# A change to a kernel

A Trainium2 kernel in raw Bass. Each change is traced through the code before it is run; then its result is given, and at the end why.

## The inputs

From the reference program:

~~~python
D_MODEL = 1024
BATCH = 1
SEQ = 256
DEPTH = 2
N_EVEN = (DEPTH + 1) // 2
N_ODD = DEPTH // 2
NORM_EPS = 1e-6
HEAD_DIM = 64
ROPE_DIM = HEAD_DIM // 4
ROPE_THETA = 500000.0
MASK_NEG = -1e30
RWKV_HEADS = 8
RWKV_WIDTH = RWKV_HEADS * HEAD_DIM
RWKV_DECAY_RANK = 32
RWKV_A_RANK = 32
RWKV_GATE_RANK = 96
RWKV_GN_EPS = 64e-5
RWKV_COLS = 3 * RWKV_WIDTH + RWKV_DECAY_RANK + RWKV_A_RANK + RWKV_GATE_RANK
RWKV_SPLITS = [RWKV_WIDTH, 2 * RWKV_WIDTH, 3 * RWKV_WIDTH, 3 * RWKV_WIDTH + RWKV_DECAY_RANK, 3 * RWKV_WIDTH + RWKV_DECAY_RANK + RWKV_A_RANK]
NSA_Q_HEADS = 8
NSA_KV_HEADS = 2
NSA_GROUP = NSA_Q_HEADS // NSA_KV_HEADS
NSA_WIDTH = NSA_Q_HEADS * HEAD_DIM
NSA_KV_WIDTH = NSA_KV_HEADS * HEAD_DIM
NSA_COLS = NSA_WIDTH + 6 * NSA_KV_WIDTH + 3 * NSA_Q_HEADS
NSA_SPLITS = [NSA_WIDTH + i * NSA_KV_WIDTH for i in range(7)]
CMP_BLOCK = 32
CMP_STRIDE = 16
CMP_HIDDEN = 2 * HEAD_DIM
SLC_BLOCK = 64
SLC_TOPN = 16
SLC_Q_CHUNK = 64
WINDOW = 512
WIN_BLOCK = 128
~~~

The reference program's inputs, by name, type and shape:

~~~text
x: float32 [1, 256, 1024]
norm_mix: float32 [2, 1024]
norm_ffn: float32 [2, 1024]
norm_final: float32 [1024]
hyb_w_in: float32 [1, 1024, 3000]
hyb_w_out: float32 [1, 1024, 1024]
rwkv_mu: float32 [1, 1696]
rwkv_w0: float32 [1, 512]
rwkv_w_up: float32 [1, 32, 512]
rwkv_a0: float32 [1, 512]
rwkv_a_up: float32 [1, 32, 512]
rwkv_g_up: float32 [1, 96, 512]
rwkv_k_k: float32 [1, 512]
rwkv_k_a: float32 [1, 512]
rwkv_r_k: float32 [1, 8, 64]
rwkv_gn_w: float32 [1, 512]
rwkv_gn_b: float32 [1, 512]
nsa_pe_k: float32 [1, 32, 64]
nsa_w1_k: float32 [1, 2048, 128]
nsa_b1_k: float32 [1, 128]
nsa_w2_k: float32 [1, 128, 64]
nsa_pe_v: float32 [1, 32, 64]
nsa_w1_v: float32 [1, 2048, 128]
nsa_b1_v: float32 [1, 128]
nsa_w2_v: float32 [1, 128, 64]
ssm_w_in: float32 [1, 1024, 5152]
ssm_conv_w: float32 [1, 4, 3072]
ssm_conv_b: float32 [1, 3072]
ssm_dt_bias: float32 [1, 32]
ssm_a_log: float32 [1, 32]
ssm_d: float32 [1, 32]
ssm_norm_w: float32 [1, 2048]
ssm_w_out: float32 [1, 2048, 1024]
moe_wg: float32 [2, 1024, 4]
moe_bg: float32 [2, 4]
moe_we: float32 [2, 1024, 32]
moe_be: float32 [2, 32]
moe_w_gate: float32 [2, 32, 1024, 512]
moe_w_up: float32 [2, 32, 1024, 512]
moe_w_down: float32 [2, 32, 512, 1024]
~~~

## The kernel

This version passes the check below. Parts that the changes do not touch are left out, as marked.

~~~python
import math
import numpy as np
import concourse.bass as bass
from concourse import mybir
from contextlib import ExitStack
F32 = mybir.dt.float32
F32R = mybir.dt.float32r
U32 = mybir.dt.uint32
I32 = mybir.dt.int32
ALU = mybir.AluOpType
ACT = mybir.ActivationFunctionType
AX = mybir.AxisListType
P = 128
D = 1024
SEQ = 256
HALVES = SEQ // P
KD = D // P
BANK = 512
# ... lines 19 to 32 left out
MH = 32
# ... lines 34 to 36 left out
SSM_COLS = DI + XBC + MH
NXT = XBC // P
EXPERTS, EG, EPG, FH = 32, 4, 8, 512
CAP, CAP_S = 64, 32
# ... lines 41 to 47 stand in the diff
OVER_RING = 2
FIRST_KEY = 16384.0
def columns(spec):
    at, out = 0, {}
    for name, n in spec:
        out[name] = (at, n)
        at += n
    return out, at
CHK = 64
# ... lines 57 to 67 stand in the diff
                       ("rb0", 1), ("rb1", 1)])
ROWS, NROWS = columns([("mix0", D), ("ffn0", D), ("mix1", D), ("ffn1", D), ("final", D), ("gn_w", RW),
                       ("gn_b", RW), ("dt_bias", MH), ("a_log", MH)])
def shape_tables():
    c = np.zeros((P, NCONST), np.float32)
    def put(name, v):
        at, n = CONST[name]
# ... lines 75 to 90 left out
    put("slots", np.tile(np.arange(P) % CAP, (P, 1)))
    put("slots_s", np.tile(np.arange(P) % CAP_S, (P, 1)))
    e = np.arange(EXPERTS)
    put("key", np.tile(np.maximum(FIXED - e, 0) * FIRST_KEY - e, (P, 1)))
    put("scankeep", np.tile((np.arange(SEQ) % CHK != 0), (P, 1)))
# ... lines 96 to 112 left out
        self.key, self.n, self.new = key, 0, new
    def one(self, mark=None):
        self.n += 1
        if mark is not None:
            assert mark not in self.new, mark
            self.new[mark] = (self.key, self.n)
        return 1
def build(nc, a, known, new):
    ctx = ExitStack()
    sem = lambda name: ctx.enter_context(nc.semaphore(name))
    pe_done, act_done, dve_done, pool_done = sem("pe_done"), sem("act_done"), sem("dve_done"), sem("pool_done")
    sems = {"pe": pe_done, "act": act_done, "dve": dve_done, "pool": pool_done}
    E = {k: Count(k, new) for k in sems}
    PE, AC, DV, PO = E["pe"], E["act"], E["dve"], E["pool"]
    def at(*mark):
        who, n = known.get(mark, ("pe", 1))
# ... lines 129 to 142 stand in the diff
    def row_src(name):
        o, n = ROWS[name]
        return a["rows"][0:1, o:o + n].to_broadcast([P, n])
    turn = {"n": {}, "at": {}, "last": [None] * 8}
    def take(pe, *job, pool=tuple(range(8))):
        n = turn["n"].get(pool, 0)
        turn["n"][pool] = n + 1
        b = pool[n % len(pool)]
        if turn["last"][b] is not None:
            pe.wait_ge(*at("read", *turn["last"][b]))
        turn["last"][b] = job
        new[("bank",) + job] = ("pe", b)
        return bank[b]
    def bank_of(*job):
        return bank[known.get(("bank",) + job, ("pe", 0))[1]]
    def rep(ap, n, axis=1):
        ap = ap.unsqueeze(axis)
        shape = list(ap.shape)
        shape[axis] = n
# ... lines 162 to 179 stand in the diff
                act_done, AC.one(("std", tag, t)))
    def norm_dve(dve, tag, std, rstd, hg, turns=True):
# ... lines 182 to 188 stand in the diff
            dve.wait_ge(dve_done, DV.n)
            if turns:
                nc.vector.tensor_scalar(diag[:, t, :], C("ident"), rstd[:, t:t + 1], None, ALU.mult).then_inc(
                    dve_done, DV.one(("u", tag, t)))
            else:
                nc.vector.tensor_scalar(hg[:, t, :], hg[:, t, :], rstd[:, t:t + 1], None, ALU.mult).then_inc(
                    dve_done, DV.one(("u", tag, t)))
    def turn_pe(pe, tag, hg, tiles, pool=tuple(range(8))):
        for t in range(HALVES):
            pe.wait_ge(*at("u", tag, t))
            for q in range(tiles // 4):
                b = take(pe, "turn", tag, t, q, pool=pool)
                for k in range(4):
                    i = nc.tensor.matmul(b[:, k * P:(k + 1) * P], hg[:, t, (4 * q + k) * P:(4 * q + k + 1) * P],
                                         diag[:, t, :], start=True, stop=True)
                i.then_inc(pe_done, PE.one(("turn", tag, t, q)))
    def turn_act(act, tag, dst, tiles):
        for t in range(HALVES):
            for q in range(tiles // 4):
                act.wait_ge(*at("turn", tag, t, q))
                nc.scalar.copy(dst[:, 4 * q:4 * q + 4, t * P:(t + 1) * P],
                               bank_of("turn", tag, t, q)[:, :].rearrange("p (k t) -> p k t", k=4)).then_inc(
                    act_done, AC.one(("read", "turn", tag, t, q)))
    s_ld = {n: sem("ld_" + n) for n in ("x", "small", "gain", "w0", "w1", "w2", "par", "nsaw", "wj", "out", "rw", "ident")}
# ... lines 213 to 215 left out
    def load(eng, name, dst, src):
        loads[name] += 16
        eng.dma_start(dst, src).then_inc(s_ld[name], 16)
    def load_gain(sp, tag):
        n = NORMS.index(tag)
        if n:
            sp.wait_ge(*at("hg", NORMS[n - 1], 1))
        load(sp, "gain", gain[:, :], row_src(tag))
    def load_router(sp, layer):
        load(sp, "rw", rw[:, :, :], a["router"][layer].rearrange("(k p) n -> p k n", p=P))
    class Area:
        def __init__(self, at):
            self.at = at
        def __call__(self, name, shape, dt=F32):
            lo = self.at
            self.at = lo + 32 * (-(-4 * math.prod(shape[1:]) // 32))
            assert self.at <= AREA_END, name
            return nc.alloc_sbuf_tensor_at(name, shape, dt, offset=lo)
# ... lines 234 to 246 stand in the diff
    count, caps = moe("count", [P, EXPERTS]), moe("caps", [P, EXPERTS])
    over = moe("over", [P, 4])
# ... lines 249 to 268 stand in the diff
    raw_main = [sem(f"m_raw{c}") for c in range(NSLOT)]
    raw_over = [[sem(f"o{layer}_raw{c}") for c in range(OVER_RING * CHUNKS)] for layer in range(2)]
    moe_srcs = [[a[n][layer].rearrange("e (p k) f -> e p (k f)", p=P) for n in ("moe_w_gate", "moe_w_up", "moe_w_down")]
                for layer in range(2)]
    def load_chunk(sp, layer, e, c, slot, landed):
        src, half = (moe_srcs[layer][c % 2], c // 2) if c < 4 else (moe_srcs[layer][2], c - 4)
        sp.dma_start(raw[:, slot, :], src[bass.ds(e, 1), :, half * DC:(half + 1) * DC].rearrange(
            "e p n -> p (e n)")).then_inc(landed, 16)
    def load_matrix(sp, layer, e, m, slot, landed):
        sp.dma_start(raw[:, slot:slot + 2, :].rearrange("p s n -> p (s n)"),
                     moe_srcs[layer][m][bass.ds(e, 1), :, :].rearrange("e p n -> p (e n)")).then_inc(landed, 16)
# ... lines 280 to 302 left out
    def main_piece(layer, s, c):
        n = unit_of(s, c)
        landed, count = LANDED[layer, n]
        return n % NSLOT, raw_main[landed], count
    hyb = Area(AREA)
# ... lines 308 to 328 left out
    ss, std, rstd = (hyb(n, [P, HALVES]) for n in ("ss", "std", "rstd"))
# ... lines 330 to 342 left out
    hyb_carried = hyb.slots()
# ... lines 344 to 346 left out
    uT = hyb("uT", [P, KD, SEQ])
    qk = hyb("qk", [P, HALVES, 2 * HEADS, HD])
    bon = hyb("bon", [P, HALVES, HEADS])
    st8 = hyb("st8", [P, HALVES, HEADS])
    hyb_half = hyb.slots()
# ... lines 352 to 357 stand in the diff
    w1 = front[:, :].rearrange("p (l m) -> p l m", m=P)
    ar = front[:, 0:2 * D].rearrange("p (c x s) -> p c x s", c=4, x=2)
    vt = front[:, 2 * D:3 * D].rearrange("p (t d) -> p t d", t=HALVES)
    kt = front[:, 3 * D:4 * D].rearrange("p (t d) -> p t d", t=HALVES)
# ... lines 362 to 364 left out
    akr, xr_, wu = (ring_[:, 2 * D * i:2 * D * (i + 1)].rearrange("p (n x s) -> p n x s", n=SL, x=2) for i in range(3))
# ... lines 366 to 375 left out
    S = dd[:, :, :].rearrange("p j (c s) -> p j c s", c=4)
# ... lines 377 to 394 left out
    LAST = LEVELS[-1]
# ... lines 396 to 398 left out
    at64 = lambda q: slice(CHK * q, CHK * q + CHK)
    head = lambda e, c: slice((2 * c + e) * HD, (2 * c + e + 1) * HD)
    chunk = lambda t, q: slice(t * P + CHK * q, t * P + CHK * (q + 1))
    tok = lambda t: slice(t * P, (t + 1) * P)
    with nc.Block(name="hyb", no_gpsimd_drain=True) as block:
        @block.sync
        def _(sp):
# ... lines 406 to 412 stand in the diff
            load(sp, "par", par[0:W_RANK, 0:RW], a["rwkv_w_up"][0])
            load(sp, "par", par[W_RANK:W_RANK + A_RANK, 0:RW], a["rwkv_a_up"][0])
            load(sp, "par", par[0:G_RANK, RW:2 * RW], a["rwkv_g_up"][0])
            load(sp, "par", gn_w, row_src("gn_w"))
            load(sp, "par", gn_b, row_src("gn_b"))
            for x, n in enumerate("kv"):
                load(sp, "nsaw", w2[:, x, :], a["nsa_w2_" + n][0])
                load(sp, "nsaw", pe_[HD * x:HD * x + HD, :], a["pe_" + n])
            load_router(sp, 0)
            load_gain(sp, "ffn0")
            sp.wait_ge(*at("turn", "mix0", 1, 1))
# ... lines 424 to 442 left out
        def _(dve):
            V = nc.vector
            def go(ins, *mark):
                ins.then_inc(dve_done, DV.one(mark or None))
# ... lines 447 to 505 left out
            def compressed_out(t):
# ... lines 507 to 510 left out
                did(V.tensor_tensor(mixn[:, t, :], mixn[:, t, :], otmp[:, :], ALU.add), "cmpout", t)
# ... lines 512 to 514 left out
            nc.vector.memset(eps_n[:, 3:4], 0.0)
            nc.vector.memset(z[:, :, 0:1], 0.0)
            nc.vector.memset(zlo[:, :, 0:1], 0.0).then_inc(dve_done, DV.one(("consts",)))
# ... lines 518 to 524 stand in the diff
            dve.wait_ge(*at("read", "nsa", 1, 1))
            trig = [rep(C(n).rearrange("p (t d) -> p t d", t=HALVES), 2 * HEADS, 2) for n in ("cos", "sin")]
            rope(qk[:, :, :, :], *trig,
                 [rp[:, i].rearrange("p t (n d) -> p t n d", d=ROPE_HALF) for i in range(4)], "rope")
            dve.wait_ge(s_ld["nsaw"], 16 * 6)
# ... lines 530 to 554 left out
                go(V.tensor_tensor_scan(cum[:, c, :], C("scankeep"), dcy[:, c, :], 0.0, ALU.mult, ALU.add))
# ... lines 556 to 572 left out
            for e in range(2):
                dve.wait_ge(*at("sc", e))
                for t in range(HALVES):
                    go(V.scalar_tensor_tensor(out=pc[:, e, t], in0=bank_of("sc", e)[
                        :, 4 * NCMP * t:4 * NCMP * (t + 1)].rearrange("p (m c) -> p m c", m=4), scalar=SCALE,
                        in1=rep(cpen[:, t, :], 4), op0=ALU.mult, op1=ALU.add), *(("read", "sc", e) if t else ()))
# ... lines 579 to 617 left out
            go(V.tensor_tensor(tri, tri, rep(C("ident64"), SL), ALU.add), "tri0")
# ... lines 619 to 629 left out
            go(V.tensor_tensor(triT, triT, rep(C("ident64"), SL), ALU.add), "triT0")
# ... lines 631 to 699 left out
                    go(V.tensor_tensor(mt[:, j - 1], both[:, :, 1, :], rep(C("ident64"), 4), ALU.add), "mt", j)
# ... lines 701 to 707 left out
                did(V.tensor_tensor(S[:, j + 1], gs[:, j - 1], rep(scl[:, :, j], HD, 2), ALU.mult), "S", j + 1)
# ... lines 709 to 716 left out
            for t in range(HALVES):
                rows = slice(0, P) if t else slice(CHK, P)
# ... lines 719 to 742 left out
        def _(act):
# ... lines 744 to 746 left out
            act.wait_ge(s_ld["x"], 16)
            A.copy(junk[:, 0:1], h[:, 0, 0:1]).then_inc(act_done, AC.one())
# ... lines 749 to 756 left out
            def exps(i):
                t, br, g = UNITS[i]
                act.wait_ge(*at("nmx", i))
                for n in range(GQ):
                    s = pr[:, i % 2, n, 0:P * (t + 1)]
                    o = 2 * (n % 2) + n // 2
                    A.activation(s, s, ACT.Exp, bias=nmx[:, i, n:n + 1], accum_out=den[:, i, o:o + 1]).then_inc(
# ... lines 764 to 855 left out
            def products_read(l):
                for g in range(2):
# ... lines 858 to 860 left out
                    A.copy(prod[:, HEADS * g:HEADS * g + HEADS, :],
                           bank_of("prod", l, g)[:, :].rearrange("p (c s) -> p c s", s=CHK)).then_inc(
# ... lines 863 to 922 left out
        def _(pe):
            T = nc.tensor
            left, right = (0, 1, 2, 3), (4, 5, 6, 7)
            ident = C("ident")
            def weights(g):
                pe.wait_ge(s_ld[f"w{g % 2}"], 16 * (g // 2 + 1))
# ... lines 929 to 936 left out
            def by_channels(g, kind, j):
                w = weights(g)
                b = take(pe, "feat", kind, j, pool=left)
                for c in range(2):
                    for k in range(KD):
                        i = T.matmul(b[:, c * SEQ:(c + 1) * SEQ], w[:, k, (2 * j + c) * P:(2 * j + c + 1) * P],
                                     uT[:, k, :], start=(k == 0), stop=(k == KD - 1))
# ... lines 944 to 946 left out
            def turned(job, cols, pool):
                b = take(pe, *job, pool=pool)
                for n, x in enumerate(cols):
                    i = T.transpose(b[:, n * P:(n + 1) * P], x, ident)
# ... lines 951 to 957 stand in the diff
            by_tokens(1, 512)
            new[("group", 1)] = ("pe", PE.n)
# ... lines 960 to 962 left out
            for x, (o, m) in enumerate(LO):
                b = take(pe, "lo", x, pool=left)
                for k in range(KD):
# ... lines 966 to 1057 left out
            for t in range(HALVES):
                for m in range(4):
                    for e in range(2):
                        i = T.matmul(bs[e][:, (4 * t + m) * NCMP:(4 * t + m + 1) * NCMP], qT[at64(e), m, tok(t)],
                                     kcT[at64(e), m // 2, :], start=True, stop=True)
                        if t and m == 3:
                            i.then_inc(pe_done, PE.one(("sc", e)))
# ... lines 1065 to 1190 left out
            for t in range(HALVES):
                pe.wait_ge(*at("read", "dTT", LAST, t))
# ... lines 1193 to 1276 left out
            pe.wait_ge(s_ld["w2"], 32)
# ... lines 1278 to 1282 left out
            pe.wait_ge(s_ld["wj"], 64)
            for t in range(HALVES):
# ... lines 1285 to 1287 left out
                for c in range(2):
                    for k in range(4):
                        i = T.matmul(js[t][c][:, :], srcr[:, k, tok(t)], wo_r[k][:, c * BANK:(c + 1) * BANK],
                                     start=False, stop=(k == 3))
# ... lines 1292 to 1297 stand in the diff
    TURNS = (BIG - FIXED) // 2
    MAIN_PLAN = "L" * (FIXED // 2) + "SL" * TURNS + "S" * ((EXPERTS - BIG) // 2 - TURNS)
    OVER_PLAN = "L" * (OVER // 2)
# ... lines 1301 to 1306 left out
    main_pass = Pass("m")
    over_pass = [Pass("o0"), Pass("o1")]
    def experts(layer, then):
        tag = f"ffn{layer}"
        new[("h", tag, 0)] = new[("h", tag, 1)] = ("dve", DV.n)
# ... lines 1312 to 1318 stand in the diff
        def router_act(act):
            S = nc.scalar
            norm_act(act, tag, junk_, ss_, std_)
            warm_table(act, ACT.Exp)
            turn_act(act, tag, uT_, KD)
            act.wait_ge(*at("logits", tag))
            S.activation(lgT[:, :], bank_of("logits", tag)[:, 0:SEQ], ACT.Identity, bias=FT(f"rb{layer}")).then_inc(
                act_done, AC.one(("read", "logits", tag)))
            act.wait_ge(*at("de", tag))
            for t in range(HALVES):
                S.activation(gex[:, t, :], bank_of("folded", tag)[:, t * LG:t * LG + EG], ACT.Exp, bias=ngm[:, t:t + 1],
                             accum_out=gsum[:, t:t + 1]).then_inc(act_done, AC.one())
            S.activation(de[:, :], de[:, :], ACT.Exp).then_inc(act_done, AC.one(("rexp", tag)))
# ... lines 1332 to 1357 stand in the diff
        def router_dve(dve):
            V = nc.vector
            def go(ins, *mark):
                ins.then_inc(dve_done, DV.one(mark or None))
            def did(ins, *mark):
# ... lines 1363 to 1368 stand in the diff
            dve.wait_ge(*at("folded", tag))
            lg = bank_of("folded", tag)[:, 0:HALVES * LG].rearrange("p (t c) -> p t c", t=HALVES)
# ... lines 1371 to 1400 left out
            dve.wait_ge(*at("rank", tag))
            did(V.tensor_copy(rank[:, :, :], bank_of("rank", tag)[:, 0:HALVES * EXPERTS].rearrange(
                "p (t e) -> p t e", t=HALVES)), "read", "rank", tag)
        def weights_dve(dve):
            V = nc.vector
            def go(ins):
                ins.then_inc(dve_done, DV.one())
# ... lines 1408 to 1413 left out
        def counts_dve(dve):
# ... lines 1415 to 1418 left out
            dve.wait_ge(*at("count", tag))
            counted = bank_of("count", tag)[:, 0:EXPERTS]
            did(V.scalar_tensor_tensor(out=key[:, 0, :], in0=counted, scalar=float(EXPERTS), in1=C("key"), op0=ALU.mult,
                                       op1=ALU.add))
# ... lines 1423 to 1431 left out
        def main_sync(sp, ps, b0, first, last):
# ... lines 1433 to 1435 left out
            for n in range(first, last):
# ... lines 1437 to 1439 left out
                elif n % CHUNKS == 0:
                    if s == FIXED:
                        sp.wait_ge(ps.s["order"], layer + 1)
                    e = ordered_expert(sp, seq, s)
                if whole(n):
                    if n % 2 == 0:
                        sp.wait_ge(ps.s["used"], max(freed(n), freed(n + 1)))
                        load_matrix(sp, layer, e, n % CHUNKS // 2, n % NSLOT, raw_main[n % NSLOT])
                else:
                    sp.wait_ge(ps.s["used"], freed(n))
                    load_chunk(sp, layer, e, c, n % NSLOT, raw_main[n % NSLOT])
        def over_sync(sp, ps, b0, tau):
            for s in range(OVER):
# ... lines 1453 to 1455 left out
                for c in range(CHUNKS):
                    if s >= OVER_RING:
                        sp.wait_ge(ps.s["used"], USES * (b0 + s - OVER_RING) + FREED[c])
                    slot = over_slot(s, c)
                    load_chunk(sp, layer, e, c, slot, raw_over[layer][slot - OVER_SLOT])
            sp.wait_ge(ps.s["used"], USES * (b0 + OVER))
            sp.sem_inc(ps.s["ring"], 1)
        def act_pass(act, ps, b0, p0, plan):
            S = ps.s
            def evict_x(half, gathered, taken, t, small):
                act.wait_ge(S[gathered], p0 + t + 1)
                dst, n = (xg_s, CAP_S) if small else (xg, CAP)
                nc.scalar.copy(dst[:, :, 4 * half:4 * half + 4, :].rearrange("p x k s -> p k x s"),
                               bank[SIDE_BANK][:, 0:8 * n].rearrange("p (k x s) -> p k x s", k=4, x=2)).then_inc(
# ... lines 1470 to 1472 left out
            def run(t):
                small, next_small, first, last = pair_of(plan, t)
                n, to = (CAP_S, sg_s) if small else (CAP, sg[:, :, :])
                for odd in range(2):
                    e = t * 2 + odd
                    act.wait_ge(S["used"], USES * (b0 + e) + 2)
                    nc.scalar.copy(gus[:, :, :], bank[GU_BANK][:, :].rearrange("p (q j) -> p j q", j=4)).then_inc(
                        S["gus"], 1)
                    act.wait_ge(S["turned"], b0 + e + 1)
# ... lines 1482 to 1488 left out
        def dve_pass(dve, ps, b0, p0, plan, table, s0, sorts, rank):
# ... lines 1490 to 1494 left out
            def select(ids, small):
                to, slots = (sel_s, C("slots_s")[:, 0:CAP_S]) if small else (sel, C("slots")[:, 0:CAP])
# ... lines 1497 to 1504 left out
                        i = V.tensor_scalar(selw[:, t, x, :], C("slots_s") if small else C("slots"),
                                            rank[:, t, bass.ds(ids[x], 1)], comb[:, t, bass.ds(ids[x], 1)],
                                            ALU.is_equal, ALU.mult)
                i.then_inc(S["selw"], 1)
            def sort():
# ... lines 1510 to 1524 left out
                dve.wait_ge(S["order"], layer + 1)
# ... lines 1526 to 1534 left out
                dve.wait_ge(S["tiles"], layer + 1)
# ... lines 1536 to 1544 left out
            def run(t):
                small, next_small, first, last = pair_of(plan, t)
                n, gated, out = (CAP_S, sg_s, aT_s) if small else (CAP, sg[:, :, :], aT[:, :, :])
                for odd in range(2):
                    e = t * 2 + odd
                    dve.wait_ge(S["silu"], b0 + e + 1)
                    V.tensor_tensor(out, bank[TURN_BANK][:, 0:8 * n].rearrange("p (j x) -> p j x", j=4)[:, :, n:2 * n],
                                    gated, ALU.mult).then_inc(S["act"], 1)
                    if not odd:
                        dve.wait_ge(S["misc"], p0 + t + 1)
                        V.tensor_copy(selT[:, :, :], bank[SIDE_BANK][:, :].rearrange("p (x t) -> p x t", x=2)).then_inc(
                            S["pt"], 1)
                        if not last:
                            ids = [ordered_expert(dve, table, s0 + t * 2 + 2 + x) for x in range(2)]
                            dve.wait_ge(S["gb"], p0 + t + 1)
                            select(ids, next_small)
                            weigh(ids, next_small)
                    dve.wait_ge(S["used"], USES * (b0 + e + 1))
                    V.tensor_copy(ys[:, :], bank[Y_BANK][:, :]).then_inc(S["y"], 1)
            for t in range(len(plan)):
                run(t)
        def pe_pass(pe, ps, b0, p0, plan, piece, opens, closes):
            S = ps.s
            T = nc.tensor
            def gather(half, done, small):
# ... lines 1570 to 1574 left out
                i.then_inc(S[done], 1)
# ... lines 1576 to 1581 left out
            def misc(t):
# ... lines 1583 to 1588 left out
                i.then_inc(S["misc"], 1)
            def project(odd, t, at_piece):
                for k in range(KD):
# ... lines 1592 to 1599 left out
                    if k % 4 == 3:
                        i.then_inc(S["used"], 1)
            def project_s(odd, t, at_piece):
                if not odd:
                    pe.wait_ge(S["xb"], p0 + t + 1)
                for half in range(2):
# ... lines 1606 to 1616 left out
                    i.then_inc(S["used"], 1)
# ... lines 1618 to 1625 left out
            def down(at_piece):
                for c in (4, 5):
# ... lines 1628 to 1635 left out
                    i.then_inc(S["used"], 1)
            def down_s(at_piece):
                for half in range(2):
                    slot, landed, count_ = at_piece(4 + half)
                    pe.wait_ge(landed, count_)
                    for n in range(2):
                        for jj in range(2):
                            c = 2 * n + jj
                            i = T.matmul(bank[Y_BANK][CAP_S * c:CAP_S * c + CAP_S, :], aT_s[:, 2 * half + jj, :],
# ... lines 1645 to 1655 stand in the diff
            gather_a(0, plan[0] == "S")
            gather_b(0, plan[0] == "S")
            def run(t):
                small, next_small, first, last = pair_of(plan, t)
                pe.wait_ge(S["xa"], p0 + t + 1)
                for odd in range(2):
                    e = t * 2 + odd
                    at_piece = lambda c: piece(2 * t + odd, c)
                    (project_s if small else project)(odd, t, at_piece)
# ... lines 1665 to 1671 stand in the diff
                        misc(t)
                    elif not last:
                        gather_a(t + 1, next_small)
                    pe.wait_ge(S["act"], b0 + e + 1)
                    (down_s if small else down)(at_piece)
                    if odd and not last:
                        gather_b(t + 1, next_small)
# ... lines 1679 to 1685 stand in the diff
        cut, cut2 = base + 2 * CUT, base2 + CUT
        done = base + EXPERTS
        ov = over_pass[layer]
# ... lines 1689 to 1693 left out
        with nc.Block(name="experts" + tag, no_gpsimd_drain=True) as block:
            @block.sync
            def _(sp):
# ... lines 1697 to 1700 left out
                sp.wait_ge(main_pass.s["tiles"], layer + 1)
# ... lines 1702 to 1705 left out
            def _(act):
# ... lines 1707 to 1709 left out
                router_act(act)
                act_pass(act, main_pass, base, base2, FIRST_PLAN)
                act.wait_ge(main_pass.s["tiles"], layer + 1)
# ... lines 1713 to 1718 stand in the diff
                    dve.wait_ge(main_pass.s["sc"], cut)
                    nc.vector.tensor_copy(over[:, :], over[:, :]).then_inc(ov.s["shift"], 1)
                    dve_pass(dve, ov, (tau - 1) * OVER, (tau - 1) * (OVER // 2), OVER_PLAN, ranked, 0,
                             False, later)
                    dve.wait_ge(ov.s["sc"], tau * OVER)
                    nc.vector.tensor_scalar(later[:, :, :], later[:, :, :], float(CAP), None, ALU.subtract).then_inc(
                        ov.s["caps"], 1)
                    dve.wait_ge(ov.s["caps"], tau)
                router_dve(dve)
                dve_pass(dve, main_pass, base, base2, FIRST_PLAN, seq, 0, True, rank)
# ... lines 1729 to 1739 stand in the diff
                    def piece(s, c):
                        slot = over_slot(s, c)
                        return slot, raw_over[layer][slot - OVER_SLOT], ((tau - 1) * (OVER // OVER_RING) + s // OVER_RING + 1) * 16
                    pe.wait_ge(ov.s["shift"], tau)
                    pe_pass(pe, ov, (tau - 1) * OVER, (tau - 1) * (OVER // 2), OVER_PLAN, piece, False, False)
                router_pe(pe)
                pe_pass(pe, main_pass, base, base2, FIRST_PLAN, lambda s, c: main_piece(layer, s, c), True, False)
                pe.wait_ge(main_pass.s["tiles"], layer + 1)
# ... lines 1748 to 1763 stand in the diff
    ring = mam("ring", [P, 4, 2, BW])
    ss2, std2, rstd2 = (mam(n, [P, HALVES]) for n in ("ss2", "std2", "rstd2"))
    dtv = mam("dtv", [P, HALVES, MH])
    ad = mam("ad", [P, HALVES, MH])
    acs = mam("acs", [P, HALVES, 2, MH])
    csT = mam("csT", [2 * MH, SEQ])
    mam_scanned = mam.slots()
    zs = mam("zs", [P, DI // P, SEQ])
# ... lines 1772 to 1776 left out
    u2 = front2[:, 0:2 * D].rearrange("p (t d) -> p t d", t=HALVES)
    junk2 = front2[:, 3 * D:4 * D]
    xt, xdt = (front2[:, 2 * D * i:2 * D * (i + 1)].rearrange("p (b t d) -> p b t d", b=2, t=HALVES) for i in range(2))
    HPG = MH // GROUPS
# ... lines 1781 to 1785 left out
    ring0 = {n: loads[n] for n in loads}
    def load_group(sp, n):
# ... lines 1788 to 1799 stand in the diff
    new[("h", "mix1", 0)] = new[("h", "mix1", 1)] = ("dve", DV.n)
    with nc.Block(name="ssm", no_gpsimd_drain=True) as block:
        @block.sync
        def _(sp):
            load_router(sp, 1)
            load_gain(sp, "ffn1")
# ... lines 1806 to 1808 left out
            for g in range(GROUPS):
# ... lines 1810 to 1815 left out
                if g == 2:
                    load_ahead(sp, 1, 5, mam_projected)
                    sp.wait_ge(*at("ssmy", MH // 2 - 1))
# ... lines 1819 to 1822 left out
        def _(pool):
            G = nc.gpsimd
            pool.wait_ge(*at("dtok"))
            for g in range(GROUPS):
                if g >= 2:
                    pool.wait_ge(*at("used", 4 * g - 5))
# ... lines 1829 to 1835 left out
        def _(dve):
            V = nc.vector
            def go(ins, *mark):
                ins.then_inc(dve_done, DV.one(mark or None))
# ... lines 1840 to 1857 left out
            def decays(i):
                if i >= 4:
                    dve.wait_ge(*at("used", i - 4))
# ... lines 1861 to 1883 left out
            def normed(g):
                dve.wait_ge(*at("ysqrt", g))
                did(V.reciprocal(rs[:, :], rs[:, :]))
                for c in range(4 * g, 4 * g + 4):
                    go(V.scalar_tensor_tensor(out=xc[:, c, :], in0=xc[:, c, :], scalar=FT("ssm_norm")[:, c:c + 1],
# ... lines 1889 to 1894 stand in the diff
                go(V.tensor_tensor(dtv[:, t, :], bank_of("dt", t)[:, 0:MH], mpar[:, 0:MH], ALU.add), "read", "dt", t)
            dve.wait_ge(dve_done, DV.n)
            did(V.tensor_scalar(ad[:, :, :], dtv[:, :, :], 0.0, None, ALU.max))
            go(V.scalar_tensor_tensor(out=dtv[:, :, :], in0=ad[:, :, :], scalar=-2.0, in1=dtv[:, :, :],
                                      op0=ALU.mult, op1=ALU.add), "nabs")
            conv(0)
            dve.wait_ge(*at("ln1p"))
            did(V.tensor_tensor(dtv[:, :, :], dtv[:, :, :], ad[:, :, :], ALU.add), "dtok")
# ... lines 1903 to 1974 left out
        def _(act):
# ... lines 1976 to 2003 left out
            def square(g):
# ... lines 2005 to 2007 left out
                A.activation(sq2[:, :, :], xc[:, 4 * g:4 * g + 4, :], ACT.Square).then_inc(
# ... lines 2009 to 2018 left out
            act.wait_ge(s_ld["small"], ring0["small"] + 48)
            act.wait_ge(*at("nabs"))
            A.activation(dtv[:, :, :], dtv[:, :, :], ACT.Exp).then_inc(act_done, AC.one())
            A.activation(mpar[:, MH:2 * MH], mpar[:, MH:2 * MH], ACT.Exp).then_inc(act_done, AC.one())
# ... lines 2023 to 2086 left out
        def _(pe):
            T = nc.tensor
            ident = C("ident")
            def project(n, j):
                kind, g = MG[n]
                pe.wait_ge(s_ld[f"w{n % 3}"], ring0[f"w{n % 3}"] + 16 * (n // 3 + 1))
# ... lines 2093 to 2115 left out
            def pair(i):
# ... lines 2117 to 2128 left out
                new[("used", i)] = ("pe", PE.n)
            def total(g):
                pe.wait_ge(*at("square", g))
                b = take(pe, "sum", g)
# ... lines 2133 to 2139 stand in the diff
                b = take(pe, "dt", t)
                for k in range(KD):
                    i = T.matmul(b[:, 0:MH], uT2[:, k, t * P:(t + 1) * P], wdt[:, k, :], start=(k == 0),
                                 stop=(k == KD - 1))
# ... lines 2144 to 2150 left out
            T.matmul(b[:, MH:2 * MH], C("upto"), ad[:, 1, :], start=False, stop=True).then_inc(
# ... lines 2152 to 2209 left out
            def joined(g):
                pe.wait_ge(*at("yn", 4 * g + 3))
                pe.wait_ge(s_ld[("wj", "par")[g % 2]], ring0[("wj", "par")[g % 2]] + 16 * (g // 2 + 1))
                for t in range(HALVES):
                    for c in range(2):
                        for k in range(4):
                            i = T.matmul(js[t][c][:, :], xc[:, 4 * g + k, t * P:(t + 1) * P],
                                         wo2[:, g % 2, k, c * BANK:(c + 1) * BANK], start=(g == 0 and k == 0),
# ... lines 2218 to 2222 left out
            joined(0)
            total(3)
# ... lines 2225 to 2231 stand in the diff
        o_f = sb(fin, "o_f", [P, HALVES, D])
        new[("h", "final", 0)] = new[("h", "final", 1)] = ("dve", DV.n)
        with nc.Block(name="final", no_gpsimd_drain=True) as block:
            @block.sync
            def _(sp):
                for t in range(HALVES):
                    sp.wait_ge(*at("u", "final", t))
                    load(sp, "out", a["out"][0, t * P:(t + 1) * P, :], o_f[:, t, :])
# ... lines 2240 to 2247 left out
def kernel(**inputs):
# ... lines 2249 to 2253 left out
    rows = _np.zeros((1, NROWS), _np.float32)
# ... lines 2255 to 2265 left out
    for name, key in (("w0", "rwkv_w0"), ("a0", "rwkv_a0"), ("k_k", "rwkv_k_k"), ("k_a", "rwkv_k_a"),
                      ("r_k", "rwkv_r_k"), ("b1_k", "nsa_b1_k"), ("b1_v", "nsa_b1_v"), ("conv_w", "ssm_conv_w"),
                      ("conv_b", "ssm_conv_b"), ("ssm_norm", "ssm_norm_w")):
# ... lines 2269 to 2289 left out
        at, _ = FEAT[f"rb{i}"]
# ... lines 2291 to 2293 left out
    for last in (False, True):
# ... lines 2295 to 2302 left out
~~~

## The check

Each version is built for the chip and then run in the instruction-level simulator with its race detector on. The run must end, and the outputs must be finite and agree with the reference within bounds. A version can fail by a data race, a semaphore race, a deadlock, NaN or inf, wrong values, a read of memory that it has not written, or a refusal by the build. The simulator fills memory that was never written with NaN and refuses most reads of bytes that still belong to an earlier tile. The race detector takes semaphore waits and drains, with what follows from them, as order. Queue order serves between TensorE's matmuls and transposes, except in the row-tile case below; on another engine it does not order a compute instruction's write after an earlier compute instruction's read, whatever the distance. It also counts as data races, when nothing orders them, two engines on one PSUM bank and 32-partition quadrant, reads included; two matmuls from different row tiles of one tiling mode into one bank and quadrant; and two Pool instructions in which different Q7 cores both read or both write the same 16 partitions, the cores being counted from each operand's start partition. A wait on an engine's compute instruction covers its earlier compute instructions. Most reads of SBUF or PSUM bytes last written under another tensor's name are refused, padding included.

## Change 1, to the kernel above

~~~diff
--- before.py
+++ after.py
@@ -41,7 +41,7 @@
 E0, LG, LW = 8, 40, 64
 DC = 2048
 CHUNKS = 6
-NSLOT = 21
+NSLOT = 24
 FIXED = -(-NSLOT // CHUNKS)
 BIG = 10
 OVER = FIXED + 16
@@ -57,11 +57,11 @@
 NCHK = SEQ // CHK
 LEVELS = range(1, 6)
 CONST, NCONST = columns([("ident", 128), ("before", 128), ("upto", 128), ("ones", 128),
-                         ("headones", 2), ("headsum", 32), ("headspread", 512), ("ident64", CHK), ("slots", 128),
-                         ("slots_s", 128), ("key", 32),
-                         ("scankeep", 256), ("strict_upto", 2 * CHK),
+                         ("ident64", CHK), ("slots", 128), ("slots_s", 128), ("key", 32),
+                         ("headones", 2), ("headsum", 32), ("headspread", 512), ("scankeep", 256), ("strict_upto", 2 * CHK),
                          ("causal", 256), ("cmpok", 30), ("cos", 16), ("sin", 16), ("ccos", 8), ("csin", 8),
                          ("lev0", CHK), ("levT", 6 * CHK)])
+SHARED = CONST["headones"][0]
 FEAT, NFEAT = columns([("mu", 12), ("mu_wa", 1), ("mu_g", 1), ("w0", 4), ("a0", 4), ("k_k", 4),
                        ("k_a", 4), ("r_k", 4), ("b1_k", 1), ("b1_v", 1), ("conv_w", 4 * NXT), ("conv_b", NXT),
                        ("ssm_d", DI // P), ("ssm_norm", DI // P),
@@ -129,14 +129,15 @@
         return sems[who], n
     def sb(stack, name, shape, dt=F32):
         return stack.enter_context(nc.sbuf_tensor(name, shape, dt))
-    bank = [ctx.enter_context(nc.psum_tensor(f"bank{i}", [P, BANK], F32)) for i in range(8)]
-    h = sb(ctx, "h", [P, HALVES, D])
-    cst = sb(ctx, "cst", [P, NCONST])
+    sums = ctx.enter_context(nc.psum_tensor("sums", [P, HALVES, D], F32))
+    bank = [ctx.enter_context(nc.psum_tensor(f"bank{i}", [P, BANK], F32)) for i in range(4)]
+    bank += [sums[:, i // 2, (i % 2) * BANK:(i % 2 + 1) * BANK] for i in range(4)]
+    cst = sb(ctx, "cst", [P, SHARED])
     feat = sb(ctx, "feat", [P, NFEAT])
     eps_n = sb(ctx, "eps_n", [P, 4])
     def C(name, rows=P):
         o, n = CONST[name]
-        return cst[0:rows, o:o + n]
+        return cst[0:rows, o:o + n] if o < SHARED else cst_hyb[0:rows, o - SHARED:o - SHARED + n]
     def FT(name, rows=P):
         o, n = FEAT[name]
         return feat[0:rows, o:o + n]
@@ -162,18 +163,17 @@
         return ap.to_broadcast(shape)
     warm = sb(ctx, "warm", [P, 16])
     warmed = [0]
-    diag = sb(ctx, "diag", [P, HALVES, P])
-    gain = sb(ctx, "gain", [P, D])
-    rw = sb(ctx, "rw", [P, KD, LW])
     NORMS = ("mix0", "ffn0", "mix1", "ffn1", "final")
     def warm_table(act, func):
         n = warmed[0]
         warmed[0] += 1
         nc.scalar.activation(warm[:, n:n + 1], eps_n[:, 3:4], func)
+    def residual(tag, t):
+        return (sums if tag in ("mix1", "final") else h)[:, t, :]
     def norm_act(act, tag, junk, ss, std):
         for t in range(HALVES):
             act.wait_ge(*at("h", tag, t))
-            nc.scalar.activation(junk[:, :], h[:, t, :], ACT.Square, accum_out=ss[:, t:t + 1]).then_inc(
+            nc.scalar.activation(junk[:, :], residual(tag, t), ACT.Square, accum_out=ss[:, t:t + 1]).then_inc(
                 act_done, AC.one(("ss", tag, t)))
             act.wait_ge(act_done, AC.n)
             nc.scalar.activation(std[:, t:t + 1], ss[:, t:t + 1], ACT.Sqrt, scale=1.0 / D, bias=eps_n[:, 0:1]).then_inc(
@@ -182,7 +182,7 @@
         dve.wait_ge(s_ld["gain"], 16 * (NORMS.index(tag) + 1))
         for t in range(HALVES):
             dve.wait_ge(*at("h", tag, t))
-            nc.vector.tensor_tensor(hg[:, t, :], h[:, t, :], gain[:, :], ALU.mult).then_inc(
+            nc.vector.tensor_tensor(hg[:, t, :], residual(tag, t), gain[:, :], ALU.mult).then_inc(
                 dve_done, DV.one(("hg", tag, t)))
             dve.wait_ge(*at("std", tag, t))
             nc.vector.reciprocal(rstd[:, t:t + 1], std[:, t:t + 1]).then_inc(dve_done, DV.one())
@@ -234,13 +234,15 @@
         def slots(self):
             return (self.at - AREA) // SLOT_BYTES
     AREA, AREA_END, SLOT_BYTES = 32 * (-(-nc.sbuf_base // 32)), nc.sbuf_usable_end, 4 * DC
+    h = Area(AREA)("h", [P, HALVES, D])
+    ux = Area(AREA)("ux", [P, HALVES, KD, P])
+    AREA += 32 * (-(-4 * HALVES * D // 32))
     ring_area = Area(AREA)
     raw = ring_area("raw", [P, NSLOT, DC])
     hg_, uT_ = (Area(AREA + (NSLOT - 2 + i) * SLOT_BYTES) for i in range(2))
     hg_, uT_ = hg_("hg", [P, HALVES, D]), uT_("uT", [P, KD, SEQ])
     junk_ = Area(AREA + (NSLOT - 1) * SLOT_BYTES)("junk", [P, D])
     moe = Area(ring_area.at)
-    ux = moe("ux", [P, HALVES, KD, P])
     comb, rank, hit, later = (moe(n, [P, HALVES, EXPERTS]) for n in ("comb", "rank", "hit", "later"))
     tiles_f, tiles_i = moe("tf", [P, 1]), moe("ti", [P, 1], I32)
     key = moe("key", [P, EXPERTS // 8, EXPERTS])
@@ -249,20 +251,26 @@
     high = moe("high", [P, 8])
     ranked, seq = moe("ranked", [P, EXPERTS], U32), moe("seq", [P, EXPERTS], I32)
     ss_, std_, rstd_ = (moe(n, [P, HALVES]) for n in ("ss", "std", "rstd"))
-    lgT = moe("lgT", [P, SEQ])
     top, etop = (moe(n, [P, HALVES, 8]) for n in ("top", "etop"))
     topi, etopi = (moe(n, [P, HALVES, 8], U32) for n in ("topi", "etopi"))
     pen, gex = (moe(n, [P, HALVES, EG]) for n in ("pen", "gex"))
+    mpar = Area(moe.at)("mpar", [P, 2 * MH])
     le = moe("le", [P, HALVES, EXPERTS])
     gsum, ngm, de = (moe(n, [P, HALVES]) for n in ("gsum", "ngm", "de"))
     w01 = moe("w01", [P, HALVES, 2])
     hits = moe("hits", [P, 2, HALVES, EXPERTS])
+    wdt = Area(moe.at)("wdt", [P, KD, MH])
     sel = moe("sel", [P, HALVES, 2, CAP])
+    gain = Area(moe.at + 4 * 2 * KD * CAP_S)("gain", [P, D])
+    xg = moe("xg", [P, 2, KD, CAP])
     selw = moe("selw", [P, HALVES, 2, P])
-    xg = moe("xg", [P, 2, KD, CAP])
     selT = moe("selT", [P, 2, SEQ])
+    rw = Area(moe.at)("rw", [P, KD, LW])
     gus = moe("gus", [P, 4, P])
-    sg, aT = moe("sg", [P, 4, CAP]), moe("aT", [P, 4, CAP])
+    lgT = Area(moe.at)("lgT", [P, SEQ])
+    sg = moe("sg", [P, 4, CAP])
+    diag = Area(moe.at)("diag", [P, HALVES, P])
+    aT = moe("aT", [P, 4, CAP])
     ys = moe("ys", [P, BANK])
     NCHUNK = EXPERTS * CHUNKS
     FREED = (1, 1, 2, 2, 3, 4)
@@ -352,6 +360,7 @@
     mixr = hyb("mixr", [P, HALVES, RW])
     amt, dcy = R4("amt"), R4("dcy")
     wr = hyb("wr", [P, 2, KD, BANK])
+    cst_hyb = hyb("cst_hyb", [P, NCONST - SHARED])
     flat = lambda ap, *dims: ap.rearrange("p " + " ".join(dims) + " -> p (" + " ".join(dims) + ")")
     u = front[:, 0:2 * D].rearrange("p (t d) -> p t d", t=HALVES)
     junk = front[:, 3 * D:4 * D]
@@ -406,7 +415,8 @@
             load(sp, "x", h[:, :, :], a["x"][0].rearrange("(t p) d -> p t d", p=P))
             load(sp, "ident", cst[:, 0:P], a["tables"][:, 0:P])
             load_gain(sp, "mix0")
-            load(sp, "small", cst[:, P:], a["tables"][:, P:])
+            load(sp, "small", cst[:, P:], a["tables"][:, P:SHARED])
+            load(sp, "small", cst_hyb[:, :], a["tables"][:, SHARED:])
             load(sp, "small", feat[:, :], a["feat"])
             for g in range(2):
                 load(sp, f"w{g}", wr[:, g, :, 0:GRP[g][1]], w_hyb[:, :, GRP[g][0]:GRP[g][0] + GRP[g][1]])
@@ -518,7 +528,7 @@
             dve.wait_ge(s_ld["ident"], 16)
             dve.wait_ge(s_ld["x"], 16)
             norm_dve(dve, "mix0", std, rstd, u)
-            dve.wait_ge(s_ld["small"], 32)
+            dve.wait_ge(s_ld["small"], 48)
             ok = C("cmpok").rearrange("p (t n) -> p t n", t=HALVES)
             go(V.tensor_scalar(cpen[:, :, :], ok, 1.0, 1e30, ALU.subtract, ALU.mult))
             did(V.tensor_tensor(rkw[:, :, :], rep(C("headones"), 4), rep(FT("r_k"), 2, 2), ALU.mult), "rkw")
@@ -951,7 +961,7 @@
                 i.then_inc(pe_done, PE.one(job))
             turn_pe(pe, "mix0", u, KD)
             pe.wait_ge(s_ld["ident"], 16)
-            pe.wait_ge(s_ld["small"], 32)
+            pe.wait_ge(s_ld["small"], 48)
             pe.wait_ge(*at("read", "turn", "mix0", 1, 1))
             by_tokens(0, 512)
             new[("group", 0)] = ("pe", PE.n)
@@ -1292,6 +1302,7 @@
                     i.then_inc(pe_done, PE.one(("join", "hyb", t, c)))
     GU_BANK, TURN_BANK, Y_BANK, SIDE_BANK = 0, 1, 2, 3
     USES = 4
+    FREE = (GU_BANK, TURN_BANK, Y_BANK, SIDE_BANK)
     ACC = (4, 5, 6, 7)
     EVENTS = ("used", "sel", "selw", "ga", "gb", "misc", "xa", "xb", "pt", "gus", "turned", "silu", "act", "y", "sc", "shift",
               "order", "caps", "tiles", "ring")
@@ -1312,7 +1323,6 @@
         ids = C("slots")[:, 0:EXPERTS]
         def router_sync(sp):
             load_ahead(sp, layer, ahead[layer], NSLOT - 2)
-            load_gain(sp, NORMS[2 * layer + 2])
             sp.wait_ge(*at("uhi", tag, 1))
             sp.wait_ge(*at("logits", tag))
             load_ahead(sp, layer, NSLOT - 2, NSLOT)
@@ -1332,26 +1342,32 @@
             warm_table(act, ACT.Silu)
         def router_pe(pe):
             T = nc.tensor
-            turn_pe(pe, tag, hg_, KD, pool=ACC)
+            for t in range(HALVES):
+                pe.wait_ge(*at("h", tag, t))
+                for n in range(2):
+                    i = T.matmul(bank[ACC[2 * t + n]][:, :], C("ident"), h[:, t, n * BANK:(n + 1) * BANK], start=True,
+                                 stop=False)
+            i.then_inc(pe_done, PE.one(("opened", tag)))
+            turn_pe(pe, tag, hg_, KD, pool=FREE)
             pe.wait_ge(s_ld["rw"], 16 * (layer + 1))
             pe.wait_ge(*at("read", "turn", tag, 1, 1))
-            b = take(pe, "logits", tag, pool=ACC)
+            b = take(pe, "logits", tag, pool=(GU_BANK,))
             for k in range(KD):
                 lo = LW * (k % 2)
                 i = T.matmul(b[lo:lo + LW, 0:SEQ], rw[:, k, :], uT_[:, k, :], start=(k < 2), stop=(k >= KD - 2))
             i.then_inc(pe_done, PE.one(("logits", tag)))
             pe.wait_ge(*at("read", "logits", tag))
-            b = take(pe, "folded", tag, pool=ACC)
+            b = take(pe, "folded", tag, pool=(TURN_BANK,))
             for t in range(HALVES):
                 i = T.matmul(b[:, t * LG:(t + 1) * LG], lgT[:, t * P:(t + 1) * P], C("ident64")[:, 0:LG], start=True,
                              stop=True)
             i.then_inc(pe_done, PE.one(("folded", tag)))
             pe.wait_ge(*at("hit", tag))
-            b = take(pe, "rank", tag, pool=ACC)
+            b = take(pe, "rank", tag, pool=(SIDE_BANK,))
             T.matmul(b[:, 0:HALVES * EXPERTS], C("before"), hit[:, :, :], start=True, stop=False)
             T.matmul(b[:, EXPERTS:2 * EXPERTS], C("ones"), hit[:, 0, :], start=False, stop=True).then_inc(
                 pe_done, PE.one(("rank", tag)))
-            b = take(pe, "count", tag, pool=ACC)
+            b = take(pe, "count", tag, pool=(Y_BANK,))
             for t in range(HALVES):
                 i = T.matmul(b[:, 0:EXPERTS], C("ones"), hit[:, t, :], start=(t == 0), stop=(t == HALVES - 1))
             i.then_inc(pe_done, PE.one(("count", tag)))
@@ -1363,6 +1379,7 @@
                 go(ins, *mark)
                 dve.wait_ge(dve_done, DV.n)
             norm_dve(dve, tag, std_, rstd_, hg_)
+            dve.wait_ge(*at("opened", tag))
             for t in range(HALVES):
                 go(V.tensor_scalar(ux[:, t], hg_[:, t, :].rearrange("p (q k) -> p k q", k=KD), rstd_[:, t:t + 1], None,
                                    ALU.mult), "uhi", tag, t)
@@ -1645,11 +1662,11 @@
                                          raw[:, slot, jj * D + n * BANK:jj * D + (n + 1) * BANK],
                                          start=(half == 0), stop=(half == 1))
                     i.then_inc(S["used"], 1)
-            def scatter(x, start, stop=False):
+            def scatter(x, stop=False):
                 for t in range(HALVES):
                     for n in range(2):
                         i = T.matmul(bank[ACC[2 * t + n]][:, :], selT[CAP * n:CAP * n + CAP, x, t * P:(t + 1) * P],
-                                     ys[CAP * n:CAP * n + CAP, :], start=start, stop=stop)
+                                     ys[CAP * n:CAP * n + CAP, :], start=False, stop=stop)
                 i.then_inc(S["sc"], 1)
             if opens:
                 pe.wait_ge(*at("uhi", tag, 1))
@@ -1665,7 +1682,7 @@
                     if not first or odd:
                         pe.wait_ge(S["pt"], p0 + t + odd)
                         pe.wait_ge(S["y"], b0 + e)
-                        scatter(1 - odd, opens and first)
+                        scatter(1 - odd)
                     pe.wait_ge(S["gus"], b0 + e + 1)
                     turned(small)
                     if not odd:
@@ -1679,7 +1696,7 @@
             for t in range(len(plan)):
                 run(t)
             pe.wait_ge(S["y"], b0 + 2 * len(plan))
-            scatter(1, False, closes)
+            scatter(1, closes)
         base = main_pass.seen
         base2 = base // 2
         main_pass.seen += EXPERTS
@@ -1713,6 +1730,7 @@
                 more(act, body)
                 act_pass(act, main_pass, cut, cut2, LAST_PLAN)
                 warm_table(act, ACT.Sqrt)
+                act.wait_ge(main_pass.s["sc"], done)
             @block.vector
             def _(dve):
                 def body(tau):
@@ -1729,11 +1747,6 @@
                 more(dve, body)
                 dve_pass(dve, main_pass, cut, cut2, LAST_PLAN, seq, 2 * CUT, False, rank)
                 dve.wait_ge(main_pass.s["sc"], done)
-                for t in range(HALVES):
-                    for n in range(2):
-                        nc.vector.tensor_tensor(h[:, t, n * BANK:(n + 1) * BANK], bank[ACC[2 * t + n]][:, :],
-                                                h[:, t, n * BANK:(n + 1) * BANK], ALU.add).then_inc(
-                            dve_done, DV.one())
             @block.tensor
             def _(pe):
                 def body(tau):
@@ -1748,16 +1761,12 @@
                 more(pe, body)
                 pe_pass(pe, main_pass, cut, cut2, LAST_PLAN, lambda s, c: main_piece(layer, 2 * CUT + s, c), False, True)
         turn["last"] = [None] * 8
-    side = Area(moe.at)
-    wdt = side("wdt", [P, KD, MH])
-    mpar = side("mpar", [P, 2 * MH])
     mam = Area(AREA)
     BW = 3 * P
-    LAST = NCHUNK % NSLOT
+    assert NCHUNK % NSLOT == 0
+    wr2 = mam("wr2", [P, 3, KD, BANK])
     uT2 = mam("uT2", [P, KD, SEQ])
     xr = mam("xr", [P, 4, 2, SEQ + 3])
-    mam.at = AREA + LAST * SLOT_BYTES
-    wr2 = mam("wr2", [P, 3, KD, BANK])
     mam_projected = mam.slots()
     front2 = mam("front2", [P, 4 * D])
     cb = mam("cb", [P, GROUPS, BW])
@@ -1788,12 +1797,18 @@
         kind, g = MG[n]
         c0 = BANK * g + (DI if kind == "x" else 0)
         load(sp, f"w{n % 3}", wr2[:, n % 3, :, :], w_ssm[:, :, c0:c0 + BANK])
+    def gain_ahead(sp, b0, tag):
+        sp.wait_ge(main_pass.s["misc"], (b0 + EXPERTS) // 2)
+        load_gain(sp, tag)
     def mixer_ahead(sp, b0):
-        sp.wait_ge(main_pass.s["used"], USES * (b0 + EXPERTS - 3) + 2)
+        sp.wait_ge(main_pass.s["used"], USES * (b0 + EXPERTS - 3))
+        sp.wait_ge(main_pass.s["gb"], (b0 + EXPERTS) // 2)
         load(sp, "small", wdt[:, :, :], w_ssm[:, :, DI + XBC:DI + XBC + MH])
         for i, name in enumerate(("dt_bias", "a_log")):
             load(sp, "small", mpar[:, i * MH:(i + 1) * MH], row_src(name))
-        for n in range(3):
+        load_group(sp, 0)
+        gain_ahead(sp, b0, "mix1")
+        for n in range(1, 3):
             load_group(sp, n)
     ahead = [hyb_half, mam_gated]
     experts(0, mixer_ahead)
@@ -1889,6 +1904,8 @@
                                               in1=rs[:, :], op0=ALU.mult, op1=ALU.mult), "yn", c)
             V.memset(xr[:, :, :, 0:3], 0.0).then_inc(dve_done, DV.one(("xr0",)))
             norm_dve(dve, "mix1", std2, rstd2, u2)
+            for t in range(HALVES):
+                go(V.tensor_copy(h[:, t, :], sums[:, t, :]), "read", "sums", t)
             dve.wait_ge(s_ld["small"], ring0["small"] + 48)
             for t in range(HALVES):
                 dve.wait_ge(*at("dt", t))
@@ -2133,7 +2150,10 @@
                 for k in range(4):
                     i = T.matmul(b[:, 0:SEQ], C("ones"), sq2[:, k, :], start=(k == 0), stop=(k == 3))
                 i.then_inc(pe_done, PE.one(("sum", g)))
-            turn_pe(pe, "mix1", u2, KD)
+            for t in range(HALVES):
+                for n in range(2):
+                    turn["last"][ACC[2 * t + n]] = ("sums", t)
+            turn_pe(pe, "mix1", u2, KD, pool=FREE)
             pe.wait_ge(s_ld["small"], ring0["small"] + 48)
             pe.wait_ge(*at("read", "turn", "mix1", 1, 1))
             for t in range(HALVES):
@@ -2225,7 +2245,7 @@
             joined(1)
             joined(2)
             joined(3)
-    experts(1, lambda sp, b0: None)
+    experts(1, lambda sp, b0: gain_ahead(sp, b0, "final"))
     with ExitStack() as fin:
         junk_f = sb(fin, "junk_f", [P, D])
         ss_f, std_f, rstd_f = (sb(fin, n, [P, HALVES]) for n in ("ss_f", "std_f", "rstd_f"))
~~~

### Trace

**1. Hunks in order.**
- `NSLOT` 21→24: `raw`, `raw_main`, `FIXED`, `hg_`, `uT_`, `junk_`.
- `CONST` reordered; `SHARED` = 832 columns.
- PSUM: `bank0..3` plus `sums` [128, 2, 1024]; `bank[4..7]` become views of `sums`; `cst` shrinks; `C()` splits over `cst`/`cst_hyb`.
- `diag`, `gain`, `rw` leave the fixed SBUF; `residual()` reads `sums` for "mix1" and "final" in `norm_act` and `norm_dve`.
- `h` and `ux` share the bytes at the old `AREA`; `AREA` moves 8192.
- Overlays: `mpar`/`le`, `wdt`/`sel`, `gain`/second half of `xg`, `rw`/`gus`, `lgT`/`sg`, `diag`/`aT`.
- `cst_hyb` allocated and loaded; "small" waits 32→48.
- `FREE`; `load_gain` leaves `router_sync`.
- `router_pe` seeds ACC banks from `h`, mark "opened"; router banks move to 0..3.
- DVE waits "opened" before writing `ux`.
- `scatter` never starts; ACT gains a wait on "sc"; the DVE add into `h` goes.
- `mam` layout reordered; `gain_ahead`, new waits in `mixer_ahead`.
- ssm: DVE copies `sums` to `h`; `turn["last"]` seeded; turns use `FREE`.
- Layer 1 loads the "final" gain.

**2. Ring arithmetic.** `FIXED` = ceil(24/6) = 4, as ceil(21/6) was. 192 % 24 = 0, so the assert holds. Expert e uses slots 6·(e % 4) onward: expert 28 slots 0–5, 29 slots 6–11, 30 slots 12–17, 31 slots 18–23.

**3. SBUF space.** Ring: +3·8192 = +24576. Freed: `ux` 8192, `gain` 4096, `rw` 2048, `diag` 1024, `lgT` 1024, `wdt` 1024, `mpar` 256, and the `cst` tail. Tail columns: 2+32+512+256+128+256+30+16+16+8+8+64+384 = 1712, so 6848 bytes. Sum 24512, net +64 before padding. Forming the total: ring 196608, `h` 8192, `cst` 3328; `moe`: 1024+64+512+128+32+32+256+96+256+64+256+96+32+512+1024+4096+2048+2048+2048+1024+1024+2048 = 18720; `warm` and `eps_n` about 96. That is 226944 before `feat`, whose `NXT` rests on the left-out `XBC`, against the 229376 bytes per partition that the Trainium skill, "SBUF — State Buffer", gives. The same page subtracts a 16 KiB scratch, but the passing layout is itself only 64 bytes smaller, so that scratch cannot have applied in full. The value of `AREA_END` is not printed; the margin stays open. `hyb` is neutral on `cst_hyb` and gains 7168.

**4. Semaphores and PSUM.** Three more `raw_main` semaphores. PSUM: 4 banks + 8 KiB = 8 banks; each `bank[4+i]` is 512 fp32 at offset 2048·i. The "small" count is three loads × 16 = 48 on both waiters, and `ring0` is taken after the hyb loads.

**5. Are hybrid constants read after hyb?** The experts and ssm lines shown use `ident`, `before`, `upto`, `ones`, `ident64`, `slots`, `slots_s`, `key`, all below `SHARED`. Closed for the printed lines.

**6. `h`/`ux` alias.** Readers of `h` in the router: PE seeds, ACT `Square`, DVE `hg`. The `ux` write follows `wait_ge(at("opened"))`, the `std` wait covers the `Square`, and `dve.wait_ge(dve_done, DV.n)` covers `hg`. Next: ssm norm reads `sums`; `tensor_copy(h, sums)` rewrites `h` under its own name before the joins. Final reads `sums`. No read under the wrong name.

**7. Seed matmuls.** `ident` (fp32) × `h[:, t, n*512:...]`, `start=True`, one per bank, 128 partitions. The Trainium skill, "PSUM — Partial Sum Buffer", says the first flag clears and the write sets the bits, so `scatter` with `start=False` adds onto `h`. The gap between seed and first scatter holds only bank 0–3 work. The earlier readers of banks 4–7 sit in the previous block.

**8. Router banks.** Turns: (0,0)→1, (0,1)→2, (1,0)→3, (1,1)→0 (`FREE` is the same tuple as `left` and shares its counter: 73, 77, 81, each 1 above a multiple of 4). Logits, bank 0, waits the read of turn (1,1); folded bank 1; rank bank 2; count bank 3. All follow the wait on ("read","turn",1,1). Reuse by the passes: gather into bank 2 against the rank read closes if it waits "sel", which DVE issues after the `did` rank copy. Bank 0 was read by ACT before PE's folded wait. Bank 1: ACT's `gex` read precedes `rexp`, and DVE needs `rexp` for `comb`; `turned` follows "gus" and gather. Bank 3: `counts_dve` must precede `down` of expert 0, which waits "act". The call site is left out, as are the lines ordering the reads against the first `turned`.

**9. Overlays read under the right name?** `rw` loaded in the mixer block, read by logits, then `gus` written after "used". `lgT` read by folded before `silu`. `diag` read by turns before `aT` (wait "silu"); rewritten by `norm_dve` in each block that has turns. `gain` at offset 4·2·8·32 = 2048: bytes 2048–6144, covering `xg[:, 1]` and all of `selw`. `xg` and `selw` are rewritten per pair after the norm. `xg_s`, `sel_s`, `sg_s` definitions are left out.

**10. `gain_ahead`.** It waits "misc" ≥ 16 (layer 0), the last pair's `misc(t)`, which reads `selw` and follows that pair's first projection. The last pair is "S" (`MAIN_PLAN` = LL, SLSLSL, 8 S), so expert 31 reads `xg_s`, 2048 bytes if packed at the start. Overflow passes are "L" but finish before `LAST_PLAN` on PE. ACT's last evict precedes "xb", which `project_s` waits on before that misc. `load_gain` also waits `hg` of the previous norm. Gain counts: ffn0 32, mix1 48, ffn1 64 (ssm), final 80, each load after the previous use.

**11. `mixer_ahead`.** "used" ≥ 4·29 = 116 means expert 28 is finished: slots 0–5, 49152 bytes, equal to `wr2` (3·8·512·4). "gb" ≥ 16 frees `sel` for `wdt`. `le` was read in the router, ordered through DVE "sel" and PE "gb". `wdt` and `mpar` are read in ssm before the next router writes `le`, `sel`.

**12. ssm reading `sums`: two engines on one bank?** ACT `Square(sums[:, t])` and DVE `hg = sums[:, t]·gain` both wait `at("h", tag, t)`, which is `("dve", DV.n)`, already met at block start. ACT: `wait h; Square(sums[:,0])`. DVE: `wait gain; wait h; tensor_tensor(hg[:,0], sums[:,0], gain)`. Both read banks 4 and 5 on all 128 partitions. DVE's first wait on ACT is `at("std", tag, 0)`, after that read. ACT has no wait on DVE's `hg` before its `Square`. With `h` in SBUF two reads were harmless; the check counts two engines on one bank and quadrant as a race, reads included, and the PSUM page records the ScalarE-read with VectorE-read collision. For t = 1 the same: DVE's `hg` 1 follows `std` 0 only, while ACT's `Square` 1 follows `std` 0 too, banks 6 and 7, unordered. The call of `norm_act` in ssm is left out, but the body of both functions is printed, and the diff adds no wait. ACT cannot wait on `hg` 1 before `Square` 0 without deadlock, since `hg` 1 follows the `std` 0 wait; a wait on `hg` 0 alone would leave t = 1 open. The conflict stands.

**13. Remaining.** The `h` copies follow `std` 1, so they are ordered after ACT; PE takes of banks 4–7 wait ("read","sums",t). The "final" norm repeats step 12.

**14. Forecast.** The space margin of step 3 is a possible build refusal, at 64 bytes of growth, and the bank reuse of step 8 is unproven. The unordered ACT and DVE reads of `sums` at the mix1 norm hold on every schedule. A PSUM bank conflict, reported as a data race, is expected.

Verdict before the run: it fails with a data race (chance of passing: 10 in 100).

### Result

The version failed with a data race.

~~~text
PsumBankConflict: PSUM bank conflict (core 0): DVE READ(sums) and the earlier Activation READ(sums) both use PSUM bank 0, partitions 0-31, and nothing orders them: the earlier instruction is Activation instruction #246 and engine DVE is only synchronized with Activation instructions through #245.
Prior Instruction I-10036 : ACT Activation wait:S[dve_done]>=273 out=[dt.float32@front2_2532_set+3072:[[4096, 128], [1, 1024]], dt.float32@ss2_2535_set:[[2, 128], [1, 1]]] in=[dt.float32@sums_set:[[2048, 128], [1, 1024]], 0, 1, 0] func=ActivationFunctionType.Square  update:S[act_done]++1
Current Instruction I-9623 : DVE TensorTensor wait:S[dve_done]>=273 out=[dt.float32@front2_2532_set:[[4096, 128], [1, 1024]]] in=[dt.float32@sums_set:[[2048, 128], [1, 1024]], dt.float32@gain_86_set:[[1024, 128], [1, 1024]]] op=AluOpType.mult  update:S[dve_done]++1
~~~

## Trying a fix

Step 12 found it: Activation #246, `Square`, and the DVE `TensorTensor` both read `sums` after only `dve_done>=273`; physical bank 0 is `bank[4]`. A repair must put each `hg` read after that half's existing ("ss", tag, t) mark, in the shared `norm_dve`, covering "final" too.

~~~diff
--- before.py
+++ after.py
@@ -183,4 +183,5 @@
         for t in range(HALVES):
             dve.wait_ge(*at("h", tag, t))
+            dve.wait_ge(*at("ss", tag, t))
             nc.vector.tensor_tensor(hg[:, t, :], residual(tag, t), gain[:, :], ALU.mult).then_inc(
                 dve_done, DV.one(("hg", tag, t)))
~~~

DVE now reads each half of `sums` only after ACT's `Square` of it; `Square` 1 beside `hg` 0 touches the other half's two banks. DVE already waits for the later `std` of the same half, so a cycle needs an ACT wait on `hg` before `Square`, and `norm_act` prints none. No space or count changes. The remaining risk is a hidden fault in the overlays or in bank reuse, where lines are left out; the build itself evidently fitted. Chance of passing: 80 in 100.

The patched version passed the check.

The run confirms that the added wait orders both halves of `sums` for "mix1" and "final"; the patched version was not run on a chip. The patch cures the fault but orders more than needed: for "mix0", "ffn0" and "ffn1", which read SBUF `h`, it orders the `hg` multiply after `Square` although two reads there do not conflict. The try's "must" is too strong: an ACT wait on ("hg", tag, t) before each `Square` t, in place of the added DVE wait, would also order both halves. It makes no cycle, because `hg` 0 waits for nothing from ACT in this norm and `hg` 1 waits only for `std` 0. "After only `dve_done>=273`" is false for DVE: `norm_dve` also waits on `s_ld["gain"]`.

## Why change 1 failed

The check states the deciding rule: two engines on one PSUM bank and 32-partition quadrant race, reads included. Before the change the `Square` in `norm_act` and the `hg` multiply in `norm_dve` read `h` in SBUF, where two reads do not conflict. The change makes both read `sums` for "mix1" and "final" and adds no wait between them. On a chip, by the Trainium skill, "PSUM — Partial Sum Buffer", overlapping ScalarE and VectorE reads there raise error 1004 and mostly return wrong data.

The trace in hindsight. Step 12 decided it, and it holds. It rested on the left-out call of `norm_act` in ssm; the message confirms that no wait there orders the two reads. Steps 1, 3 and 8 hold slips that do not touch the verdict. `SHARED` is 512 + 64 + 128 + 128 + 32 = 864 columns, not the 832 of step 1, so `cst` takes 3456 bytes, not 3328. Step 3 also counts `count` and `caps` as 128 bytes where they take 256, so `moe` is 18848 and the total before `feat` is 227200, not 226944; the net growth of 64 stands. Step 8 swaps two banks: rank and the gathers use `SIDE_BANK`, which is 3, and count and `down` use `Y_BANK`, which is 2.

The first run already settles step 3's space doubt, which rested on the unprinted values of `AREA_END` and `NXT`: the kernel built. Steps 8, 9 and 10 rested on left-out lines (the `counts_dve` call site, `xg_s`). The patched version adds one wait in `norm_dve` and leaves the overlays and bank reuses as they were, so they satisfy the simulator with that wait in place. The further conflicts, half 1 in step 12 and "final" in step 13, are closed by the same wait.

To carry over. When a change moves an operand from SBUF to PSUM, list every engine that reads or writes it and check that any two accesses by different engines to the same bank and quadrant are ordered by semaphore waits or drains, directly or through what follows from them. A shared wait on the producer does not order two readers against each other.
